# A change to a kernel

A Trainium2 kernel in raw Bass. Each change is traced through the code before it is run; then its result is given, and at the end why.

## The inputs

From the reference program:

~~~python
D_MODEL = 1024
BATCH = 1
SEQ = 256
DEPTH = 1
MEM_LEN = 256
HEAD_DIM = 64
MIX_WIDTH = D_MODEL
DA_WIDTH = MIX_WIDTH // 2
SB_WIDTH = MIX_WIDTH - DA_WIDTH
DA_HEADS = DA_WIDTH // (2 * HEAD_DIM)
DA_V = 2 * HEAD_DIM
SB_HEADS = SB_WIDTH // HEAD_DIM
DA_Q_COLS = DA_HEADS * 2 * HEAD_DIM
DA_K_COLS = DA_HEADS * 2 * HEAD_DIM
DA_V_COLS = DA_HEADS * DA_V
SB_COLS = SB_HEADS * HEAD_DIM
IN_COLS = DA_Q_COLS + DA_K_COLS + DA_V_COLS + 3 * SB_COLS
ROT_DIM = HEAD_DIM // 4
ROPE_THETA = 500000.0
X_HEADS = 4
X_HEAD_DIM = D_MODEL // X_HEADS
D_FF = 4 * D_MODEL
Q_BLOCK = 128
EPS = 1e-6
ROPE_THETA_2 = 10000.0
NORM_EPS = 1e-6
NEG = -1e30
NSA_HEADS = 12
NSA_KV_GROUPS = 3
NSA_HPG = NSA_HEADS // NSA_KV_GROUPS
CMP_BLOCK = 32
CMP_STRIDE = 16
CMP_HIDDEN = 256
SLC_BLOCK = 64
SLC_TOPK = 16
WIN_SIZE = 512
SLC_Q_BLOCK = 64
WIN_Q_BLOCK = 128
DIL_PAIRS = ((128, 1), (512, 4), (2048, 16))
DIL_GROUPS = len(DIL_PAIRS)
DIL_HPG = 4
DIL_HEADS = DIL_GROUPS * DIL_HPG
def setup_inputs(seed=0):
    out = dict(first_inputs(seed))
    for name, value in second_inputs(seed + 1).items():
        if name != "x":
            out[name + "_2"] = value
    return out
def setup_inputs(seed=0):
    import zlib
    import numpy as np
    out = dict(_drawn_inputs(seed))
    spreads = {}
    factors = {'lambda_k1': 3.127,
     'lambda_q2': 3.306,
     'g_subln': 4.834,
     'g_cross': 8.0,
     'g_mem': 8.0,
     'g_mlp': 3.211,
     'norm1_g_2': 7.557,
     'q_norm_a_2': 8.0,
     'k_norm_cmp_2': 8.0,
     'k_norm_slc_2': 8.0,
     'k_norm_win_2': 8.0,
     'cmp_k_pos_2': 5.913,
     'q_norm_b_2': 8.0,
     'k_norm_b_2': 8.0,
     'norm2_g_2': 8.825,
     'cmp_v_pos_2': 6.064}
    for name, (base, spread) in spreads.items():
        noise = np.random.default_rng([zlib.crc32(name.encode()), seed]).standard_normal(out[name].shape)
        drawn = base * np.exp(spread * noise) if base else spread * noise
        out[name] = __import__('jax').numpy.asarray(drawn.astype(out[name].dtype))
    for name, factor in factors.items():
        out[name] = (out[name] * factor).astype(out[name].dtype)
    return out
~~~

## The kernel

This version passes the check below. Parts that the changes do not touch are left out, as marked.

~~~python
import math
from contextlib import ExitStack
import numpy as np
import concourse.bass as bass
from concourse import mybir
D = 1024
S = 256
P = 128
NT = S // P
KT = D // P
HD = 64
EPS = 1e-6
# ... lines 13 to 16 left out
QA, KC, VC, KS, VS, KW, VW, GA, QB, KB, VB, GM = (
# ... lines 18 to 21 left out
C_CS2, C_SN2 = 384, 448
C_CMA, C_CMM = 512, 542
C_KCC, C_KCS = 572, 604
C_INV = 636
C_SMALL = 644
# ... lines 27 to 56 left out
def build(nc, a, out):
# ... lines 58 to 60 left out
    with ctx:
        def sb(name, shape, dt=f32):
            return ctx.enter_context(nc.sbuf_tensor(name, shape, dt))
        def sem(name):
            return ctx.enter_context(nc.semaphore(name))
# ... lines 66 to 72 left out
        gbuf = [sb(f"gain{i}", [P, D]) for i in range(2)]
        cst = sb("cst", [P, C_SMALL])
        mbf = sb("mbf", [P, P + C_ALL - C_SMALL], bf16)
        AR = sb("arena", [P, 16712])
        ST = sb("small", [P, 1710])
# ... lines 78 to 80 left out
        def small(n):
            st_at[0] += n
            assert st_at[0] <= 1710, st_at[0]
            return ST[:, st_at[0] - n:st_at[0]]
        def bank(b, n=1):
            return PS[:, 512 * b:512 * (b + n)]
        ident = cst[:, C_ID:C_ID + P]
        tri = cst[:, C_TRI:C_TRI + P]
        negones = cst[:, C_ONE:C_ONE + P]
        identb = mbf[:, 0:P]
        def maskb(col, n):
            return mbf[:, P + col - C_SMALL:P + col - C_SMALL + n]
# ... lines 93 to 104 left out
        u2 = AR[:, 0:2 * GM].rearrange("p (t c) -> p t c", t=NT)
# ... lines 106 to 111 left out
        kdup = [AR[:, 13896:14664], AR[:, 15048:15816]]
        vcB = AR[:, 13128:13896]
        pc = AR[:, 11592:12360]
        pcT = AR[:, 12360:13128]
        pr2 = [AR[:, 14664 + 512 * i:15176 + 512 * i] for i in range(4)]
# ... lines 117 to 122 stand in the diff
        eps = small(1)
        marks = small(40)
# ... lines 125 to 131 stand in the diff
        lamv = AR[:, 14848:15104]
        lamp = AR[:, 15104:15232]
        lams = small(2)
        lame = small(2)
        nlam = small(1)
        gsub = small(128)
        ss_s, y0_s, rs_s = small(8), small(8), small(8)
        posf = small(2)
        ang = small(32)
        rn = small(32)
# ... lines 142 to 148 stand in the diff
        w2sb = sb("w2sb", [P, 2, 2, 64])
        sgn = small(72)
        smax = small(24)
        cden = small(24)
        dl = [small(24) for _ in range(4)]
        d8 = [small(8) for _ in range(3)]
        cwork = gbuf[0][:, :]
        hx, hu = cwork[:, 0:192], cwork[:, 192:384]
        kva, ksq = cwork[0:15, 0:192], cwork[0:15, 192:384]
        kcd = gbuf[1][0:15, 512:896]
        kcT1, kcT2 = cwork[0:15, 672:736], cwork[0:15, 736:800]
        kvb = cwork[0:15, 800:992]
        kcB = cwork[:, 576:672]
        hrow = cwork[:, 768:1024]
        scb = gbuf[1][:, 512:872]
        raw_loaded = [sem(f"raw_loaded{i}") for i in range(3)]
# ... lines 165 to 168 left out
        hi_done = sem("hi_done")
        lo_done = sem("lo_done")
# ... lines 171 to 176 stand in the diff
        tb_hi = sem("tb_hi")
        tb_evac = sem("tb_evac")
        xn_ready = sem("xn_ready")
        norm_sq = sem("norm_sq")
        norm_used = sem("norm_used")
        src_ready = sem("src_ready")
# ... lines 183 to 204 left out
        sg_sig = sem("sg_sig")
# ... lines 206 to 214 left out
        dve_step = sem("dve_step")
        act_step = sem("act_step")
        res_done = sem("res_done")
        strips, halves = [], []
# ... lines 219 to 250 left out
        MLP1 = len(strips)
        mlp_strips(a["w_up"], a["w_down"], 1, 0)
        IN2 = len(strips)
# ... lines 254 to 264 left out
        MLP2 = len(strips)
# ... lines 266 to 387 left out
        def _(sp):
            sp.dma_start(h[:, :, :], a["x"].rearrange("o (t p) d -> p (o t) d", p=P)).then_inc(x_loaded, 16)
            sp.dma_start(gbuf[0][:, :], gain_src(0)).then_inc(gain_loaded[0], 16)
            sp.dma_start(cst[:, :], a["cst"][:, 0:C_SMALL]).then_inc(cst_loaded, 16)
# ... lines 392 to 404 left out
            for n, (src, size, s) in enumerate(halves):
                if n in W1_AT:
                    sp.wait_ge(norm_used, 4)
# ... lines 408 to 411 left out
                if n in gains_at:
                    g = gains_at[n]
                    sp.wait_ge(norm_used, g - 1)
                    if g == 6:
                        sp.wait_ge(gates_in, 2)
                    sp.dma_start(gbuf[g % 2][:, :], gain_src(g)).then_inc(gain_loaded[g], 16)
# ... lines 418 to 428 left out
                dst = RAW[n % 3][:, 0:size].rearrange("p (k n) -> p k n", k=src.shape[1])
                sp.dma_start(dst, src).then_inc(raw_loaded[n % 3], 16)
                if n == 3:
                    sp.dma_start(memx, a["mem"].rearrange("o (t p) d -> p (o t) d", p=P)).then_inc(mem_loaded, 16)
                    sp.dma_start(gbuf[1][:, :], gain_src(1)).then_inc(gain_loaded[1], 16)
                if n == 4:
                    sp.dma_start(AR[:, 0:C_ALL - C_SMALL], a["cst"][:, C_SMALL:C_ALL]).then_inc(msk_loaded, 16)
# ... lines 436 to 438 left out
            for b in range(4):
                t, c = b // 2, slice(512 * (b % 2), 512 * (b % 2) + 512)
# ... lines 441 to 444 left out
        def _(pool):
            for s in range(NS):
                if s == IN2 + 13:
                    pool.wait_ge(dl_weights, 1)
                    for t in range(NT):
                        o = u2[:, t, 512:1280].rearrange("p (s c) -> p s c", c=64)
                        G = nc.gpsimd
                        G.tensor_tensor(o, o, dl[1][:, 12 * t:12 * t + 12].unsqueeze(2).broadcast_to([P, 12, 64]),
                                        ALU.mult).then_inc(pool_step, 1)
                        pool.wait_ge(pool_step, 2 * t + 1)
                        G.tensor_tensor(u2[:, t, 512:768], u2[:, t, 512:768], u2[:, t, 768:1024],
                                        ALU.add).then_inc(pool_step, 1)
                        pool.wait_ge(pool_step, 2 * t + 2)
                        G.tensor_tensor(xn[:, t, 768:1024], u2[:, t, 512:768], u2[:, t, 1024:1280],
                                        ALU.add).then_inc(dl_mixed, 1)
                for q, n in enumerate(half_of[s]):
                    if s == 0 and q == 1:
                        continue
# ... lines 463 to 470 stand in the diff
                        if i == len(parts) - 1:
                            x.then_inc(lo_done, 1)
        @block.scalar
        def _(act):
            chain = [0]
            def link(ins):
                chain[0] += 1
                ins.then_inc(act_step, 1)
                act.wait_ge(act_step, chain[0])
            def norm_stats(i, src):
                if i == 1:
                    act.wait_ge(norm_used, i)
                junk = AR[:, 4096:5120] if i == 0 else sq_junk
                for t in range(NT):
                    link(nc.scalar.activation(xn[:, t, :] if i == 1 else junk, src[:, t, :], ACT.Square,
                                              accum_out=ss_n[:, 2 * i + t:2 * i + t + 1]))
                c = slice(2 * i, 2 * i + 2)
                link(nc.scalar.activation(nr_n[:, c], ss_n[:, c], ACT.Ln, scale=1.0 / D, bias=eps))
                nc.scalar.activation(y0_n[:, c], nr_n[:, c], ACT.Exp, scale=-0.5).then_inc(norm_sq, 1)
            strip_n = [0]
            def hi(s, part=None):
                assert s == strip_n[0]
                strip_n[0] += part != 0
                if s >= 2 and part != 1:
                    act.wait_ge(strip_done, s - 1)
                for q, n in enumerate(half_of[s]):
                    if part is not None and q != part:
                        continue
                    raw_wait(act, n)
                    for c0, c1 in pieces(q, halves[n][1]):
                        nc.scalar.activation(HI[s % 2][:, 2048 * q + c0:2048 * q + c1], RAW[n % 3][:, c0:c1],
                                             ACT.Copy).then_inc(hi_done, 1)
            tb = [0]
            fill = [0]
            def fill_hi():
                buf, done = FILLS[fill[0]]
                act.wait_ge(strip_done, done)
                for b in range(4):
# ... lines 509 to 512 left out
                    nc.scalar.activation(dst[:, :, P * t:P * t + P], src, ACT.Copy).then_inc(tb_hi, 1)
                    tb[0] += 1
                fill[0] += 1
            def exps(n):
# ... lines 517 to 523 left out
                for i in range(last + 1):
                    c = slice(u["w"] * i, u["w"] * i + u["w"])
                    x = nc.scalar.activation(u["pr"][n % 2][:, c], sc[:, i // per, i % per, :], ACT.Exp,
                                             bias=nm[:, i // per, i % per:i % per + 1],
                                             accum_out=dn[:, i // per, i % per:i % per + 1])
# ... lines 529 to 546 left out
            nc.scalar.activation(lame, lams, ACT.Exp).then_inc(lam_exp, 1)
# ... lines 548 to 557 left out
            for half in range(2):
# ... lines 559 to 568 left out
                for j in js:
                    nc.scalar.activation(sbz[j % 2], sbz[j % 2], ACT.Ln, bias=1.0).then_inc(z_ln, 1)
                if half == 0:
                    act.wait_ge(sub_sq, 1)
                    link(nc.scalar.activation(y0_s, ss_s, ACT.Ln, scale=1.0 / P, bias=eps))
                    nc.scalar.activation(y0_s, y0_s, ACT.Exp, scale=-0.5).then_inc(sub_y0, 1)
                    hi(9, 1)
                for j in (2 * half, 2 * half + 1):
# ... lines 577 to 579 left out
                    nc.scalar.activation(wide(sba[j % 2]), z_bank(j), ACT.Exp).then_inc(z_at, 1)
                hi(10 + half)
            fill_hi()
            hi(12)
            fill_hi()
            hi(13)
            act.wait_ge(src_ready, 1)
            norm_stats(2, h)
            hi(14)
            hi(15)
# ... lines 590 to 592 left out
            hi(16)
            fill_hi()
            hi(17)
            act.wait_ge(src_ready, 2)
            norm_stats(3, h)
            def mlp(base, a0, abuf, before):
                for i in range(2, 16):
                    hi(base + i)
                    for j in range(8):
                        if up_strip(0, j) == i - 2:
                            act.wait_ge(sq_ready, a0 + j + 1)
                            act.wait_ge(strip_done, down_strip(base, j - 2) + 1 if j >= 2 else before)
# ... lines 605 to 635 stand in the diff
            act.wait_ge(ge_arg, 1)
            nc.scalar.activation(hu, hu, ACT.Sigmoid, scale=2.0 * math.sqrt(2.0 / math.pi)).then_inc(ge_sig, 1)
# ... lines 638 to 656 stand in the diff
                if n - U_A in (1, 2):
                    hi(IN2 + 12, n - U_A - 1)
                if n - U_A in (14, 15):
                    hi(IN2 + 13, n - U_A - 14)
                if n == U_N + 2:
                    act.wait_ge(dl_den, 1)
                    nc.scalar.activation(dl[0], dil_den, ACT.Ln).then_inc(dl_ln, 1)
                if n == U_N + 4:
                    act.wait_ge(dl_arg, 1)
                    nc.scalar.activation(dl[1], dl[1], ACT.Exp).then_inc(dl_exp, 1)
            tb[0] = TB_Y2
            fill_hi()
            hi(IN2 + 14)
            act.wait_ge(gates_in, 4)
            for c, w in ((QB, 1536), (QA, 512)):
                nc.scalar.activation(u2[:, :, c:c + w], u2[:, :, c:c + w], ACT.Sigmoid).then_inc(gates_sig, 1)
            hi(IN2 + 15)
            fill_hi()
            hi(IN2 + 16)
# ... lines 676 to 682 stand in the diff
        def _(dve):
            chain = [0]
# ... lines 685 to 687 left out
            def link(ins):
                chain[0] += 1
                ins.then_inc(dve_step, 1)
                dve.wait_ge(dve_step, chain[0])
            def signal(sm, n):
                cell = marks[:, marked[0]:marked[0] + 1]
                marked[0] += 1
                assert marked[0] <= marks.shape[1]
                V.tensor_copy(cell, eps).then_inc(sm, n)
            def newton(r, ss, y0, width):
# ... lines 698 to 703 stand in the diff
                link(V.tensor_tensor(q, q, m, ALU.mult))
                link(V.scalar_tensor_tensor(r, q, 1.5, y0, ALU.add, ALU.mult))
            def bc(ap, shape):
                return ap.broadcast_to(shape)
            tb = [0]
            fill = [0]
            def norm_apply(i, src, dst, into_xn):
                dve.wait_ge(norm_sq, i + 1)
                dve.wait_ge(gain_loaded[i], 16)
                newton(rstd_n[:, 2 * i:2 * i + 2], ss_n[:, 2 * i:2 * i + 2], y0_n[:, 2 * i:2 * i + 2], D)
                for t in range(NT):
                    x = V.scalar_tensor_tensor(dst[:, t, :], src[:, t, :], rstd_n[:, 2 * i + t:2 * i + t + 1],
                                               gbuf[i % 2][:, :], ALU.mult, ALU.mult)
# ... lines 717 to 720 left out
                signal(norm_used, 1)
            def fill_lo():
                buf, done = FILLS[fill[0]]
                dve.wait_ge(strip_done, done)
                for b in range(4):
                    t, kh = b // 2, b % 2
                    dve.wait_ge(tb_hi, 4 * fill[0] + b + 1)
                    c = slice(1024 * kh, 1024 * kh + 1024)
# ... lines 729 to 739 left out
            def evac(s, dst, scale=None, rows=None, rb=False):
                d = strips[s]
# ... lines 742 to 745 left out
                if rows is not None:
                    V.tensor_tensor(dst, src, bc(rows.unsqueeze(2), [P, NT, d["w"]]), ALU.mult).then_inc(evac_done, 1)
                elif rb:
                    V.scalar_tensor_tensor(dst.rearrange("p (c u) -> p c u", u=S),
                                           src.rearrange("p (c u) -> p c u", u=S), scale,
                                           bc(rB.unsqueeze(1), [P, 4, S]), ALU.mult, ALU.mult).then_inc(evac_done, 1)
                elif scale is None:
                    V.tensor_copy(dst, src).then_inc(evac_done, 1)
                else:
                    V.tensor_scalar(dst, src, scale, None, ALU.mult).then_inc(evac_done, 1)
                dve.wait_ge(evac_done, d["evac"])
            def bank_wait(r, b):
                if b < 3:
# ... lines 759 to 764 stand in the diff
                    t, c = b // 2, slice(512 * (b % 2), 512 * (b % 2) + 512)
                    bank_wait(r, b)
                    x = V.tensor_tensor(h[:, t, c], h[:, t, c], bank(b), ALU.add)
                    if gain is None:
                        x.then_inc(res_done, 1)
                        continue
                    link(x)
# ... lines 772 to 777 stand in the diff
            def row_scale(i):
                dve.wait_ge(norm_sq, i + 1)
                newton(rstd_n[:, 2 * i:2 * i + 2], ss_n[:, 2 * i:2 * i + 2], y0_n[:, 2 * i:2 * i + 2], D)
            def broadcast_rstd(i, dst):
                for t in range(NT):
                    x = V.tensor_scalar(diag[:, P * t:P * t + P], ident, rstd_n[:, 2 * i + t:2 * i + t + 1], None,
# ... lines 784 to 789 left out
            V.memset(eps, EPS).then_inc(rope_arg, 1)
# ... lines 791 to 793 left out
            for b in range(4):
                t, c = b // 2, slice(512 * (b % 2), 512 * (b % 2) + 512)
                V.tensor_tensor(xn[:, t, c], h[:, t, c], gbuf[0][:, c], ALU.mult).then_inc(xn_ready, 1)
            signal(norm_used, 1)
            fill_lo()
            for n_hi, raw, c0, c1 in ((2, 0, 1024, 2048), (3, 1, 2048, 4096)):
                dve.wait_ge(hi_done, n_hi)
                V.tensor_tensor(LO[0][:, c0:c1], RAW[raw][:, c0 - 2048 * raw:c1 - 2048 * raw],
                                HI[0][:, c0:c1].bitcast(f32), ALU.subtract).then_inc(lo_first, 1)
# ... lines 803 to 806 left out
            row_scale(0)
            evac(0, u_qa, rows=rstd_n[:, 0:2])
# ... lines 809 to 827 left out
            V.tensor_reduce(lams, lamp.rearrange("p (a c) -> p a c", a=2), AX.X, ALU.add).then_inc(lam_arg, 1)
            def rope1(u):
# ... lines 830 to 833 left out
                sn = bc(sc[:, 0].unsqueeze(2), [P, NT, 8, 8])
# ... lines 835 to 840 left out
                V.tensor_tensor(x2, tmp[2], tmp[3], ALU.add).then_inc(qk_ready, 1)
# ... lines 842 to 870 left out
            def post_diff(n, u):
# ... lines 872 to 877 left out
                V.tensor_tensor(w.rearrange("p (s c) -> p s c", c=P), o,
                                bc(coef[:, 0:k].unsqueeze(2), [P, k, P]), ALU.mult).then_inc(post_done, 1)
# ... lines 880 to 894 left out
            def sub_norm():
                ya = xn[:, :, 0:512]
                link(V.tensor_tensor(sq1.rearrange("p (t c) -> p t c", t=NT), ya, ya, ALU.mult))
                V.tensor_reduce(ss_s, sq1.rearrange("p (s c) -> p s c", c=P), AX.X, ALU.add).then_inc(sub_sq, 1)
# ... lines 899 to 904 left out
            for half in range(2):
                for j in (2 * half, 2 * half + 1):
                    dve.wait_ge(z_ln, j + 1)
                    V.scalar_tensor_tensor(wide(sbz[j % 2]), z_bank(j), 0.0, wide(sbz[j % 2]),
                                           ALU.max, ALU.add).then_inc(z_sp, 1)
# ... lines 910 to 919 left out
            row_scale(2)
            broadcast_rstd(2, bank(7))
            evac(12, qxT[:, 0:1024], 0.0625, rb=True)
            evac(13, qxT[:, 1024:2048], 0.0625, rb=True)
            def post_cross(n, u):
# ... lines 925 to 928 left out
                V.tensor_tensor(y, o, bc(coef[:, 0:k].unsqueeze(2), [P, k, 256]), ALU.mult).then_inc(post_done, 1)
                dve.wait_ge(post_done, n + 1)
                signal(xn_ready, 1)
# ... lines 932 to 935 left out
            residual(15, gbuf[1])
            signal(norm_used, 1)
            fill_lo()
            row_scale(3)
            broadcast_rstd(3, bank(0))
            def activate(j, done, a0, abuf, i=None):
# ... lines 942 to 944 left out
                V.scalar_tensor_tensor(act_q.rearrange("p (c u) -> p c u", u=S),
                                       bank(4 + 2 * (j % 2), 2).rearrange("p (c u) -> p c u", u=S), 0.0,
                                       bc(rB.unsqueeze(1), [P, 4, S]), ALU.max, ALU.mult).then_inc(up_evac, 1)
# ... lines 948 to 951 left out
                dve.wait_ge(a_hi, at(n, 2))
# ... lines 953 to 958 stand in the diff
                if base == MLP1:
# ... lines 960 to 990 stand in the diff
                vb = sqb[:, 0:n].rearrange("p (t m c) -> p t m c", t=NT, c=HD)
                link(V.tensor_tensor(va, x, bc(T1.rearrange("p (t c) -> p t c", t=NT).unsqueeze(2),
                                               [P, NT, heads, HD]), ALU.mult))
                dve.wait_ge(hn_sq, i + 1)
                V.tensor_reduce(ss_h[:, 0:2 * heads], sqb[:, 0:n].rearrange("p (s c) -> p s c", c=HD),
                                AX.X, ALU.add).then_inc(hn_ss, 1)
                dve.wait_ge(hn_ss, i + 1)
                t2c = T2.rearrange("p (t c) -> p t c", t=NT)
                for z in range(2):
                    link(V.tensor_tensor(vb[:, :, :, 32 * z:32 * z + 32], x[:, :, :, 32 - 32 * z:64 - 32 * z],
                                         bc(t2c[:, :, 32 * z:32 * z + 32].unsqueeze(2), [P, NT, heads, 32]), ALU.mult))
                link(V.tensor_tensor(va, va, vb, ALU.add))
                dve.wait_ge(hn_y0, i + 1)
                newton(rs_h[:, 0:2 * heads], ss_h[:, 0:2 * heads], y0_h[:, 0:2 * heads], HD)
                r = bc(rs_h[:, 0:2 * heads].rearrange("p (t m) -> p t m", t=NT).unsqueeze(3), [P, NT, heads, HD])
                for o in outs:
                    link(V.tensor_tensor(o, va, r, ALU.mult))
                signal(hn_done, 1)
            def u2_evac(c):
                evac(IN2 + c, u2[:, :, 512 * c:512 * c + strips[IN2 + c]["w"]], rows=r45)
            def dup_views(buf):
                v = buf.rearrange("p (t g d c) -> p t g d c", t=NT, g=3, d=2)
                return [v[:, :, :, 0, :], v[:, :, :, 1, :]]
# ... lines 1014 to 1022 stand in the diff
            src = bank(4 + tb[0] % 4)
# ... lines 1024 to 1035 left out
                tb[0] += 1
            dve.wait_ge(tb_evac, tb[0])
# ... lines 1038 to 1048 stand in the diff
            dve.wait_ge(tb_done, tb[0] + 1)
            src = bank(4 + tb[0] % 4)[:, 0:256].rearrange("p (h r) -> p h r", h=2)
            p4 = posh.rearrange("p (h v) -> p h v", h=2)
            link(V.tensor_copy(p4, src[:, :, 0:113:112]))
            V.tensor_tensor(hx4, src[:, :, 16:112].rearrange("p h (v m) -> p h v m", v=2),
                            bc(p4.unsqueeze(3), [P, 2, 2, 48]), ALU.add).then_inc(tb_evac, 1)
            tb[0] += 1
# ... lines 1056 to 1067 stand in the diff
            dve.wait_ge(tb_done, tb[0] + 1)
            assert tb[0] + 1 == TB_W2, tb[0]
# ... lines 1070 to 1079 left out
            V.tensor_reduce(ss_h[0:15, 0:3], ksq.rearrange("p (g c) -> p g c", g=3), AX.X, ALU.add).then_inc(kc_ss, 1)
            V.tensor_tensor(ka, k3, bc(kcT1.unsqueeze(1), [15, 3, 64]), ALU.mult)
            for z in range(2):
                V.tensor_tensor(kv[:, :, 32 * z:32 * z + 32], k3[:, :, 32 - 32 * z:64 - 32 * z],
                                bc(kcT2[:, 32 * z:32 * z + 32].unsqueeze(1), [15, 3, 32]), ALU.mult)
# ... lines 1085 to 1087 left out
            link(V.tensor_tensor(kva, kva, kvb, ALU.add))
            dve.wait_ge(kc_y0, 1)
            newton(rs_h[0:15, 0:3], ss_h[0:15, 0:3], y0_h[0:15, 0:3], HD)
            for d in range(2):
                last = V.tensor_tensor(kd[:, :, d], ka, bc(rs_h[0:15, 0:3].unsqueeze(2), [15, 3, HD]), ALU.mult)
            last.then_inc(kc_ready, 1)
# ... lines 1094 to 1102 stand in the diff
            link(V.tensor_copy(kb[0:64, :, 0, 0:15], src[0:64]))
            V.tensor_copy(kb[64:128, :, 1, 0:15], src[64:128]).then_inc(tb_evac, 1)
# ... lines 1105 to 1113 stand in the diff
            cmm = cst[:, C_CMM:C_CMM + 30].rearrange("p (t c) -> p t c", t=NT)
            tb_take(lambda src: V.tensor_tensor(
                s4, src[:, 0:384].rearrange("p (t m c) -> p t m c", t=NT, m=12)[:, :, :, 0:15],
                bc(cma.unsqueeze(2), [P, NT, 12, CMP_N]), ALU.add))
# ... lines 1118 to 1123 stand in the diff
            g4 = sgn.rearrange("p (t m b) -> p t m b", t=NT, b=3)
            c3 = cden.rearrange("p (t m) -> p t m", t=NT)
            link(V.tensor_tensor(c3, c3, g4[:, :, :, 0], ALU.mult))
# ... lines 1127 to 1132 stand in the diff
            signal(pc_ready, 1)
            for b in range(3):
# ... lines 1135 to 1148 left out
            def post_nsa(n, u):
# ... lines 1150 to 1156 left out
                V.tensor_tensor(w.rearrange("p (s c) -> p s c", c=64),
                                bank(7)[:, 0:64 * k].rearrange("p (s c) -> p s c", c=64),
                                bc(coef[:, 0:k].unsqueeze(2), [P, k, 64]), ALU.mult).then_inc(post_done, 1)
# ... lines 1160 to 1162 left out
                for b in range(nb):
                    link(V.tensor_tensor(y, y, wv[:, :, b], ALU.add))
# ... lines 1165 to 1170 left out
            def gate_evac(g):
# ... lines 1172 to 1174 left out
                V.tensor_tensor(u2[:, :, gate_cols[g]:gate_cols[g] + 512], src,
                                bc(r45.unsqueeze(2), [P, NT, 512]), ALU.mult).then_inc(evac_done, 1)
                dve.wait_ge(evac_done, strips[s]["evac"])
# ... lines 1178 to 1184 left out
            def dilation_max():
# ... lines 1186 to 1188 left out
                V.tensor_tensor(lse, lse, bc(d8v[0].unsqueeze(2), [P, NT, 3, 4]), ALU.subtract).then_inc(dl_arg, 1)
# ... lines 1190 to 1214 left out
            for b in range(4):
# ... lines 1216 to 1221 left out
                V.tensor_tensor(xn[:, t, c], xn[:, t, c], gb, ALU.add).then_inc(xn_ready, 1)
# ... lines 1223 to 1231 left out
        def _(pe):
# ... lines 1233 to 1254 left out
            def strip(s, first=0, last=None, fill_waits={}, i=None):
# ... lines 1256 to 1263 left out
                if first == 0:
# ... lines 1265 to 1269 left out
                    elif d["need_evac"]:
                        pe.wait_ge(evac_done, d["need_evac"])
# ... lines 1272 to 1382 left out
            def row_strips(s):
                strip(s, fill_waits={0: tb[0] - 3, 8: tb[0] - 1})
# ... lines 1385 to 1400 left out
            strip(0, fill_waits={0: tb[0] - 2, 8: tb[0]})
# ... lines 1402 to 1414 left out
            pe.wait_ge(evac_done, strips[2]["evac"])
            def hook1(i):
# ... lines 1417 to 1420 left out
                if i == 0:
                    pe.wait_ge(evac_done, strips[5]["evac"])
# ... lines 1423 to 1460 left out
            for half in range(2):
# ... lines 1462 to 1467 left out
                pe.wait_ge(evac_done, strips[7]["evac"])
# ... lines 1469 to 1477 left out
            pe.wait_ge(evac_done, strips[13]["evac"])
# ... lines 1479 to 1486 left out
            strip(IN2, fill_waits={0: tb[0] - 2, 8: tb[0]})
# ... lines 1488 to 1501 left out
            head_T(lambda pair, t: u2[:, t, QA + P * pair:QA + P * pair + P], 6)
            strip(IN2 + 4)
# ... lines 1504 to 1518 left out
            strip(IN2 + 5, 0, 8)
# ... lines 1520 to 1524 left out
            strip(IN2 + 5, 8)
# ... lines 1526 to 1534 left out
            last.then_inc(tb_done, 1)
# ... lines 1536 to 1548 stand in the diff
                for pair in range(6):
                    c = 16 * (12 * t + 2 * pair)
# ... lines 1551 to 1565 stand in the diff
                for q in (2 * b, 2 * b + 1):
                    last = T.matmul(dst[:, 256 * (q % 2):256 * (q % 2) + 256], pcT[:, P * q:P * q + P],
                                    vcB[:, 256 * (q % 3):256 * (q % 3) + 256], start=True, stop=True)
# ... lines 1569 to 1577 stand in the diff
                if k == 0:
                    pe.wait_ge(evac_done, strips[IN2 + 10]["evac"])
                if k < 13:
                    strip(IN2 + 11, 16 * k // 13, 16 * (k + 1) // 13)
                elif 14 <= k < 28:
                    strip(IN2 + 12, 16 * (k - 14) // 14, 16 * (k - 13) // 14)
# ... lines 1584 to 1591 left out
            mlp_products(MLP2, NS)
# ... lines 1593 to 1610 left out
def kernel(**inputs):
# ... lines 1612 to 1617 left out
    for name in _INS:
        v = _np.ascontiguousarray(inputs[name])
        arrays[f"in_{name}"] = v
        aps[name] = nc.dram_tensor(f"in_{name}", v.shape, _mybir.dt.from_np(v.dtype), kind="ExternalInput").ap()
    arrays["in_cst"] = constants()
    aps["cst"] = nc.dram_tensor("in_cst", arrays["in_cst"].shape, _mybir.dt.float32, kind="ExternalInput").ap()
# ... lines 1624 to 1627 left out
~~~

## The check

Each version is built for the chip and then run in the instruction-level simulator with its race detector on. The run must end, and the outputs must be finite and agree with the reference within bounds. A version can fail by a data race, a semaphore race, a deadlock, NaN or inf, wrong values, a read of memory that it has not written, or a refusal by the build. The simulator fills memory that was never written with NaN and refuses most reads of bytes that still belong to an earlier tile.

## Change 1, to the kernel above

~~~diff
--- before.py
+++ after.py
@@ -117,6 +117,7 @@
         ta = AR[:, 14664:16200]
         act_q = AR[:, 14664:15688]
         comb2 = gbuf[1][:, 0:256]
+        hg = u2[:, :, 1024:2048]
         g45 = AR[:, 8520:9544]
         sq_junk = AR[:, 14664:15688]
         sqb = xn[:, :, :].rearrange("p t c -> p (t c)")[:, 0:1536]
@@ -125,7 +126,7 @@
         ss_n, y0_n, nr_n = small(14), small(14), small(14)
         t_nr1, t_nr2 = small(48), small(48)
         rstd_n = small(14)
-        r45 = small(2)
+        r45 = rstd_n[:, 10:12]
         rB, diag = AR[:, 15688:15944], AR[:, 15944:16200]
         den, nmx = small(160), small(160)
         coef = small(4)
@@ -142,7 +143,7 @@
         scs = small(32)
         rp = AR[:, 14336:14848]
         gq = small(6 * 64)
-        T1, T2 = gbuf[1][:, 256:384], gbuf[1][:, 384:512]
+        T12 = [[gbuf[1][:, c:c + 128], gbuf[1][:, c + 128:c + 256]] for c in (256, 0)]
         ss_h, y0_h, rs_h = small(24), small(24), small(24)
         posh = small(4)
         vecs = small(128)
@@ -171,6 +172,7 @@
         lo_first = sem("lo_first")
         w1_loaded = sem("w1_loaded")
         raw_used = sem("raw_used")
+        hg_ready, hg_var, h_scaled = sem("hg_ready"), sem("hg_var"), sem("h_scaled")
         strip_done = sem("strip_done")
         evac_done = sem("evac_done")
         tb_done = sem("tb_done")
@@ -463,8 +465,9 @@
                     parts = pieces(q, halves[n][1])[:1 if s == 0 else 2]
                     for i, (c0, c1) in enumerate(parts):
                         pool.wait_ge(hi_done, 3 * s + 2 * q + i + 1)
-                        for d0 in range(c0, c1, 512):
-                            d1 = min(d0 + 512, c1)
+                        size = 2048 if MLP1 + 2 <= s < IN2 or s >= MLP2 + 2 else 512
+                        for d0 in range(c0, c1, size):
+                            d1 = min(d0 + size, c1)
                             x = nc.gpsimd.tensor_tensor(LO[s % 2][:, 2048 * q + d0:2048 * q + d1], RAW[n % 3][:, d0:d1],
                                                         HI[s % 2][:, 2048 * q + d0:2048 * q + d1].bitcast(f32),
                                                         ALU.subtract)
@@ -605,31 +608,50 @@
                             c = slice(1024 * (j % 2), 1024 * (j % 2) + 1024)
                             nc.scalar.activation(XH[abuf][:, c], act_q, ACT.Copy).then_inc(a_hi, 1)
             mlp(MLP1, 0, 0, MLP1)
+            def squares(i, src, t):
+                link(nc.scalar.activation(sq_junk, src[:, t, :], ACT.Square,
+                                          accum_out=ss_n[:, 2 * i + t:2 * i + t + 1]))
             hi(IN2)
+            act.wait_ge(hg_ready, 2)
+            squares(4, h, 0)
+            squares(5, hg, 0)
             fill_hi()
-            hi(IN2 + 1)
             act.wait_ge(src_ready, 3)
-            norm_stats(4, h)
+            squares(4, h, 1)
+            hi(IN2 + 1, 0)
+            act.wait_ge(hg_ready, 4)
+            squares(5, hg, 1)
+            nc.scalar.activation(lams[:, 0:1], ss_n[:, 11:12], ACT.Copy).then_inc(norm_sq, 1)
+            act.wait_ge(hg_var, 2)
+            link(nc.scalar.activation(nr_n[:, 8:12], t_nr1[:, 0:4], ACT.Ln))
+            nc.scalar.activation(y0_n[:, 8:12], nr_n[:, 8:12], ACT.Exp, scale=-0.5).then_inc(norm_sq, 1)
+            hi(IN2 + 1, 1)
+            act.wait_ge(hg_var, 3)
+            for t in range(NT):
+                nc.scalar.activation(h[:, t, :], hg[:, t, :], ACT.Copy,
+                                     scale=rstd_n[:, 8 + t:9 + t]).then_inc(h_scaled, 1)
             hi(IN2 + 2)
-            act.wait_ge(src_ready, 4)
-            norm_stats(5, h)
-            def head_stats(i, col, heads):
+            def head_squares(i, col, heads):
                 v = sqb[:, 0:128 * heads].rearrange("p (t c) -> p t c", t=NT)
                 if i:
                     act.wait_ge(hn_done, i)
                 nc.scalar.activation(v, u2[:, :, col:col + 64 * heads], ACT.Square).then_inc(hn_sq, 1)
+            def head_roots(i, heads):
                 act.wait_ge(hn_ss, i + 1)
                 m = 2 * heads
                 link(nc.scalar.activation(y0_h[:, 0:m], ss_h[:, 0:m], ACT.Ln, scale=1.0 / HD, bias=eps))
                 nc.scalar.activation(y0_h[:, 0:m], y0_h[:, 0:m], ACT.Exp, scale=-0.5).then_inc(hn_y0, 1)
             hi(IN2 + 3)
             act.wait_ge(evac_done, strips[IN2 + 1]["evac"])
-            head_stats(0, QA, 12)
+            head_squares(0, QA, 12)
+            head_roots(0, 12)
             hi(IN2 + 4)
             hi(IN2 + 5)
             act.wait_ge(evac_done, strips[IN2 + 3]["evac"])
-            head_stats(1, KS, 3)
-            head_stats(2, KW, 3)
+            head_squares(1, KS, 3)
+            head_roots(1, 3)
+            head_squares(2, KW, 3)
+            head_roots(2, 3)
             hi(IN2 + 6)
             nc.scalar.activation(sgn.rearrange("p (t c) -> p t c", t=NT), u2[:, :, GA:GA + 36],
                                  ACT.Sigmoid).then_inc(sg_sig, 1)
@@ -638,19 +660,21 @@
             act.wait_ge(tb_done, TB_W2)
             act.wait_ge(hid_ready, 1)
             nc.scalar.activation(ksq, bank(4 + (TB_W2 - 1) % 4)[0:15, 0:192], ACT.Square).then_inc(kc_sq, 1)
-            hi(IN2 + 7)
             act.wait_ge(kc_ss, 1)
             link(nc.scalar.activation(y0_h[0:15, 0:3], ss_h[0:15, 0:3], ACT.Ln, scale=1.0 / HD, bias=eps[0:15, :]))
             nc.scalar.activation(y0_h[0:15, 0:3], y0_h[0:15, 0:3], ACT.Exp, scale=-0.5).then_inc(kc_y0, 1)
+            hi(IN2 + 7)
             act.wait_ge(evac_done, strips[IN2 + 5]["evac"])
-            head_stats(3, QB, 12)
+            head_squares(3, QB, 12)
+            head_roots(3, 12)
             hi(IN2 + 8)
-            act.wait_ge(evac_done, strips[IN2 + 6]["evac"])
-            head_stats(4, KB, 12)
-            hi(IN2 + 9)
-            hi(IN2 + 10)
             act.wait_ge(cs_arg, 1)
             nc.scalar.activation(scb[:, :], scb[:, :], ACT.Exp).then_inc(cs_exp, 1)
+            act.wait_ge(evac_done, strips[IN2 + 6]["evac"])
+            head_squares(4, KB, 12)
+            hi(IN2 + 9)
+            head_roots(4, 12)
+            hi(IN2 + 10)
             hi(IN2 + 11)
             for n in range(U_A, NU):
                 exps(n)
@@ -676,7 +700,7 @@
             hi(MLP2)
             fill_hi()
             hi(MLP2 + 1)
-            act.wait_ge(src_ready, 5)
+            act.wait_ge(src_ready, 4)
             norm_stats(6, h)
             mlp(MLP2, 8, 1, MLP2)
         @block.vector
@@ -698,6 +722,23 @@
                 n = ss.shape[1]
                 p = ss.shape[0]
                 m, q = t_nr1[0:p, 0:n], t_nr2[0:p, 0:n]
+                if n <= 3:
+                    cols = [(m[:, i:i + 1], q[:, i:i + 1], r[:, i:i + 1], ss[:, i:i + 1], y0[:, i:i + 1])
+                            for i in range(n)]
+                    for mi, qi, ri, si, yi in cols:
+                        V.tensor_scalar(mi, si, 1.0 / width, EPS, ALU.mult, ALU.add).then_inc(dve_step, 1)
+                        V.tensor_scalar(qi, yi, yi, -0.5, ALU.mult, ALU.mult).then_inc(dve_step, 1)
+                    chain[0] += 2 * n
+                    for mi, qi, ri, si, yi in cols:
+                        dve.wait_ge(dve_step, chain[0])
+                        V.tensor_scalar(qi, qi, mi, 1.5, ALU.mult, ALU.add).then_inc(dve_step, 1)
+                    chain[0] += n
+                    for mi, qi, ri, si, yi in cols:
+                        dve.wait_ge(dve_step, chain[0])
+                        V.tensor_scalar(ri, qi, yi, None, ALU.mult).then_inc(dve_step, 1)
+                    chain[0] += n
+                    dve.wait_ge(dve_step, chain[0])
+                    return
                 V.tensor_scalar(m, ss, 1.0 / width, EPS, ALU.mult, ALU.add).then_inc(dve_step, 1)
                 chain[0] += 1
                 link(V.scalar_tensor_tensor(q, y0, -0.5, y0, ALU.mult, ALU.mult))
@@ -759,6 +800,9 @@
                     dve.wait_ge(bank_done, 3 * r + b + 1)
                 else:
                     dve.wait_ge(strip_done, BANKED[r] + 1)
+            def scaled_copy(b):
+                t, c = b // 2, slice(512 * (b % 2), 512 * (b % 2) + 512)
+                V.tensor_tensor(hg[:, t, c], h[:, t, c], gbuf[0][:, c], ALU.mult).then_inc(hg_ready, 1)
             def residual(s, gain):
                 r = BANKED.index(s)
                 for b in range(4):
@@ -772,6 +816,8 @@
                     if b == 0 and s in GAIN_OF:
                         dve.wait_ge(gain_loaded[GAIN_OF[s]], 16)
                     V.tensor_tensor(xn[:, t, c], h[:, t, c], gain[:, c], ALU.mult).then_inc(xn_ready, 1)
+                    if s == IN2 - 1 and b in (1, 2):
+                        scaled_copy(b - 1)
                 if gain is not None:
                     signal(evac_done, 1)
                     signal(src_ready, 1)
@@ -953,6 +999,25 @@
                 c = slice(1024 * (j % 2), 1024 * (j % 2) + 1024)
                 V.tensor_tensor(XL[abuf][:, c], act_q, XH[abuf][:, c].bitcast(f32), ALU.subtract).then_inc(a_lo, 1)
                 dve.wait_ge(a_lo, at(n, 2))
+            cs2 = cst[:, C_CS2:C_CS2 + 64].rearrange("p (t f) -> p t f", t=NT)
+            sn2 = cst[:, C_SN2:C_SN2 + 64].rearrange("p (t f) -> p t f", t=NT)
+            def head_tables(i):
+                T1, T2 = T12[i % 2]
+                g = gq[:, 64 * i:64 * i + 64]
+                t1 = T1.rearrange("p (t h f) -> p t h f", t=NT, h=2)
+                t2 = T2.rearrange("p (t h f) -> p t h f", t=NT, h=2)
+                V.tensor_tensor(t1, bc(cs2.unsqueeze(2), [P, NT, 2, 32]),
+                                bc(g.rearrange("p (h f) -> p h f", h=2).unsqueeze(1), [P, NT, 2, 32]), ALU.mult)
+                V.scalar_tensor_tensor(t2[:, :, 0], sn2, -1.0, bc(g[:, 32:64].unsqueeze(1), [P, NT, 32]),
+                                       ALU.mult, ALU.mult)
+                link(V.tensor_tensor(t2[:, :, 1], sn2, bc(g[:, 0:32].unsqueeze(1), [P, NT, 32]), ALU.mult))
+            def kc_tables():
+                gk = gq[0:15, 320:384]
+                cc, sn = cst[0:15, C_KCC:C_KCC + 32], cst[0:15, C_KCS:C_KCS + 32]
+                V.tensor_tensor(kcT1.rearrange("p (h f) -> p h f", h=2), bc(cc.unsqueeze(1), [15, 2, 32]),
+                                gk.rearrange("p (h f) -> p h f", h=2), ALU.mult)
+                V.scalar_tensor_tensor(kcT2[:, 0:32], sn, -1.0, gk[:, 32:64], ALU.mult, ALU.mult)
+                link(V.tensor_tensor(kcT2[:, 32:64], sn, gk[:, 0:32], ALU.mult))
             def mlp(base, a0, abuf):
                 for j in (0, 1):
                     activate(j, up_strip(base, j) + 1, a0, abuf)
@@ -960,31 +1025,50 @@
                     dve.wait_ge(gain_loaded[4], 16)
                     dve.wait_ge(gain_loaded[5], 16)
                     link(V.tensor_tensor(g45, gbuf[0][:, :], gbuf[1][:, :], ALU.mult))
+                    head_tables(0)
+                    head_tables(1)
                 with dve.Fori(0, MLP_TURNS) as i:
                     for j in (2, 3):
                         activate(j, up_strip(base, j) + 1, a0, abuf, i)
             mlp(MLP1, 0, 0)
             residual(IN2 - 1, g45)
             fill_lo()
-            row_scale(4)
+            scaled_copy(2)
+            scaled_copy(3)
+            signal(norm_used, 2)
+            kc_tables()
+            dve.wait_ge(norm_sq, 5)
+            m4, v5 = t_nr1[:, 0:2], t_nr1[:, 2:4]
             for t in range(NT):
-                link(V.scalar_tensor_tensor(h[:, t, :], h[:, t, :], rstd_n[:, 8 + t:9 + t], gbuf[0][:, :],
-                                            ALU.mult, ALU.mult))
-            signal(src_ready, 1)
-            signal(norm_used, 2)
-            row_scale(5)
-            link(V.tensor_tensor(r45, rstd_n[:, 8:10], rstd_n[:, 10:12], ALU.mult))
-            cs2 = cst[:, C_CS2:C_CS2 + 64].rearrange("p (t f) -> p t f", t=NT)
-            sn2 = cst[:, C_SN2:C_SN2 + 64].rearrange("p (t f) -> p t f", t=NT)
-            def head_norm(i, col, heads, gain, outs):
-                g = gq[:, 64 * gain:64 * gain + 64]
-                t1 = T1.rearrange("p (t h f) -> p t h f", t=NT, h=2)
-                t2 = T2.rearrange("p (t h f) -> p t h f", t=NT, h=2)
-                link(V.tensor_tensor(t1, bc(cs2.unsqueeze(2), [P, NT, 2, 32]),
-                                     bc(g.rearrange("p (h f) -> p h f", h=2).unsqueeze(1), [P, NT, 2, 32]), ALU.mult))
-                link(V.scalar_tensor_tensor(t2[:, :, 0], sn2, -1.0, bc(g[:, 32:64].unsqueeze(1), [P, NT, 32]),
-                                            ALU.mult, ALU.mult))
-                link(V.tensor_tensor(t2[:, :, 1], sn2, bc(g[:, 0:32].unsqueeze(1), [P, NT, 32]), ALU.mult))
+                V.tensor_scalar(m4[:, t:t + 1], ss_n[:, 8 + t:9 + t], 1.0 / D, EPS, ALU.mult, ALU.add).then_inc(dve_step, 1)
+            chain[0] += 2
+            dve.wait_ge(dve_step, chain[0])
+            for t in range(NT):
+                V.tensor_scalar(t_nr2[:, t:t + 1], m4[:, t:t + 1], EPS, None, ALU.mult).then_inc(dve_step, 1)
+            chain[0] += 2
+            dve.wait_ge(dve_step, chain[0])
+            for t in range(NT):
+                V.tensor_scalar(v5[:, t:t + 1], ss_n[:, 10 + t:11 + t], 1.0 / D, t_nr2[:, t:t + 1],
+                                ALU.mult, ALU.add).then_inc(hg_var, 1)
+            dve.wait_ge(hg_var, 2)
+            dve.wait_ge(norm_sq, 6)
+            cols = [[x[:, i:i + 1] for x in (t_nr1, t_nr2, y0_n[:, 8:12], rstd_n[:, 8:12])] for i in range(4)]
+            for mi, qi, yi, ri in cols:
+                V.tensor_scalar(qi, yi, yi, -0.5, ALU.mult, ALU.mult).then_inc(dve_step, 1)
+            chain[0] += 4
+            dve.wait_ge(dve_step, chain[0])
+            for mi, qi, yi, ri in cols:
+                V.tensor_scalar(qi, qi, mi, 1.5, ALU.mult, ALU.add).then_inc(dve_step, 1)
+            chain[0] += 4
+            dve.wait_ge(dve_step, chain[0])
+            for mi, qi, yi, ri in cols:
+                last = V.tensor_scalar(ri, qi, yi, None, ALU.mult)
+                last.then_inc(dve_step, 1)
+            chain[0] += 4
+            dve.wait_ge(dve_step, chain[0])
+            signal(hg_var, 1)
+            def head_norm(i, col, heads, outs):
+                T1, T2 = T12[i % 2]
                 x = u2[:, :, col:col + 64 * heads].rearrange("p t (m c) -> p t m c", c=HD)
                 n = 128 * heads
                 va = ta[:, 0:n].rearrange("p (t m c) -> p t m c", t=NT, c=HD)
@@ -1014,9 +1098,11 @@
             u2_evac(0)
             u2_evac(1)
             x = u2[:, :, QA:QA + 768].rearrange("p t (m c) -> p t m c", c=HD)
-            head_norm(0, QA, 12, 0, [x])
+            head_norm(0, QA, 12, [x])
+            dve.wait_ge(h_scaled, NT)
             u2_evac(2)
             signal(at_ready, 1)
+            head_tables(2)
             u2_evac(3)
             pos = [kcx[:, c:c + 32].rearrange("p (y z) -> p y z", z=2)[:, :, 0] for c in (0, 1792)]
             dve.wait_ge(tb_done, tb[0] + 1)
@@ -1038,11 +1124,11 @@
             signal(at_ready, 1)
             for b in range(3):
                 tb_take(lambda src: V.tensor_scalar(qT[:, 512 * b:512 * b + 512], src, 0.125, None, ALU.mult))
-            head_norm(1, KS, 3, 1, dup_views(kdup[0]))
-            head_norm(2, KW, 3, 2, dup_views(kdup[1]))
+            head_norm(1, KS, 3, dup_views(kdup[0]))
             u2_evac(4)
             tb_take(lambda src: V.tensor_copy(hrow, src[:, 0:256]))
             signal(kc_ready, 1)
+            head_norm(2, KW, 3, dup_views(kdup[1]))
             V.memset(vcB, 0.0)
             V.memset(kcB, 0.0)
             hx4 = hx.rearrange("p (h v m) -> p h v m", h=2, v=2)
@@ -1056,12 +1142,8 @@
             dve.wait_ge(tb_evac, tb[0])
             link(V.scalar_tensor_tensor(hu, hx, 0.044715, hx, ALU.mult, ALU.mult))
             V.scalar_tensor_tensor(hu, hu, 1.0, hx, ALU.add, ALU.mult).then_inc(ge_arg, 1)
-            gk = gq[0:15, 320:384]
-            cc, sn = cst[0:15, C_KCC:C_KCC + 32], cst[0:15, C_KCS:C_KCS + 32]
-            V.tensor_tensor(kcT1.rearrange("p (h f) -> p h f", h=2), bc(cc.unsqueeze(1), [15, 2, 32]),
-                            gk.rearrange("p (h f) -> p h f", h=2), ALU.mult)
-            V.scalar_tensor_tensor(kcT2[:, 0:32], sn, -1.0, gk[:, 32:64], ALU.mult, ALU.mult)
-            link(V.tensor_tensor(kcT2[:, 32:64], sn, gk[:, 0:32], ALU.mult))
+            head_tables(3)
+            head_tables(4)
             dve.wait_ge(ge_sig, 1)
             V.tensor_tensor(hx, hx, hu, ALU.mult).then_inc(hid_ready, 1)
             u2_evac(5)
@@ -1094,9 +1176,6 @@
             dve.wait_ge(kc_ready, 2)
             for b in range(3):
                 tb_take(lambda src: V.tensor_copy(kT[:, 512 * b:512 * b + 512], src))
-            x = u2[:, :, QB:QB + 768].rearrange("p t (m c) -> p t m c", c=HD)
-            head_norm(3, QB, 12, 3, [x])
-            u2_evac(6)
             dve.wait_ge(tb_done, tb[0] + 1)
             src = bank(4 + tb[0] % 4)[:, 0:48].rearrange("p (g c) -> p g c", g=3)[:, :, 0:15]
             kb = kcB.rearrange("p (g z c) -> p g z c", g=3, z=2)
@@ -1105,9 +1184,9 @@
             tb[0] += 1
             dve.wait_ge(tb_evac, tb[0])
             signal(kc_ready, 1)
-            head_norm(4, KB, 12, 4, [u2[:, :, KB:KB + 768].rearrange("p t (m c) -> p t m c", c=HD)])
-            u2_evac(7)
-            dve.wait_ge(sg_sig, 1)
+            x = u2[:, :, QB:QB + 768].rearrange("p t (m c) -> p t m c", c=HD)
+            head_norm(3, QB, 12, [x])
+            u2_evac(6)
             s4 = scb[:, :].rearrange("p (t m c) -> p t m c", t=NT, m=12)
             s3 = scb[:, :].rearrange("p (s c) -> p s c", c=CMP_N)
             cma = cst[:, C_CMA:C_CMA + 30].rearrange("p (t c) -> p t c", t=NT)
@@ -1118,6 +1197,7 @@
             link(V.tensor_reduce(smax, s3, AX.X, ALU.max))
             V.tensor_tensor(s3, s3, bc(smax.unsqueeze(2), [P, 24, CMP_N]), ALU.subtract).then_inc(cs_arg, 1)
             link(V.memset(pc, 0.0))
+            dve.wait_ge(sg_sig, 1)
             dve.wait_ge(cs_exp, 1)
             link(V.tensor_reduce(cden, s3, AX.X, ALU.add))
             link(V.reciprocal(cden, cden))
@@ -1127,6 +1207,8 @@
             link(V.tensor_tensor(s4, s4, bc(cmm.unsqueeze(2), [P, NT, 12, CMP_N]), ALU.mult))
             V.tensor_tensor(pc.rearrange("p (s c) -> p s c", c=32)[:, :, 0:15], s3,
                             bc(cden.unsqueeze(2), [P, 24, CMP_N]), ALU.mult).then_inc(pc_ready, 1)
+            u2_evac(7)
+            head_norm(4, KB, 12, [u2[:, :, KB:KB + 768].rearrange("p t (m c) -> p t m c", c=HD)])
             u2_evac(8)
             tb_take(lambda src: V.tensor_copy(pcT[:, 0:512], src))
             tb_take(lambda src: V.tensor_copy(pcT[:, 512:768], src[:, 0:256]))
@@ -1536,13 +1618,13 @@
             pe.wait_ge(hn_done, 3)
             kd = [b.rearrange("p (t g c) -> p t g c", t=NT, g=3) for b in kdup]
             head_T(lambda pair, t: kd[pair // 3][:, t, pair % 3, :], 6)
-            strip(IN2 + 6)
+            strip(IN2 + 6, 0, 8)
             pe.wait_ge(kc_ready, 2)
             dst = tb_bank()
             for g in range(3):
                 last = T.transpose(dst[:, 16 * g:16 * g + 15], kcd[:, P * g:P * g + P], ident[0:15, 0:15])
             last.then_inc(tb_done, 1)
-            strip(IN2 + 7)
+            strip(IN2 + 6, 8)
             pe.wait_ge(kc_ready, 3)
             dst = tb_bank()
             for t in range(NT):
@@ -1551,15 +1633,15 @@
                     last = T.matmul(dst[:, c:c + 32], qT[:, 256 * pair + P * t:256 * pair + P * t + P],
                                     kcB[:, 32 * (pair // 2):32 * (pair // 2) + 32], start=True, stop=True)
             last.then_inc(tb_done, 1)
+            strip(IN2 + 7)
             strip(IN2 + 8)
-            strip(IN2 + 9)
             pe.wait_ge(pc_ready, 1)
             for lo4, hi4 in ((0, 4), (4, 6)):
                 dst = tb_bank()
                 for q in range(lo4, hi4):
                     last = T.transpose(dst[:, P * (q - lo4):P * (q - lo4) + P], pc[:, P * q:P * q + P], ident)
                 last.then_inc(tb_done, 1)
-            strip(IN2 + 10, 0, 8)
+            strip(IN2 + 9)
             pe.wait_ge(pc_ready, 2)
             dsts = [tb_bank() for _ in range(3)]
             for b, dst in enumerate(dsts):
@@ -1569,9 +1651,10 @@
                 last.then_inc(tb_done, 1)
             pe.wait_ge(hn_done, 4)
             head_T(lambda pair, t: u2[:, t, QB + P * pair:QB + P * pair + P], 6)
-            strip(IN2 + 10, 8)
+            strip(IN2 + 10, 0, 8)
             pe.wait_ge(hn_done, 5)
             head_T(lambda pair, t: u2[:, t, KB + P * pair:KB + P * pair + P], 6)
+            strip(IN2 + 10, 8)
             pe.wait_ge(tb_evac, tb[0])
             def hook2(i):
                 k = i - U_A
~~~

### Trace

1. The diff, in order.
 - New `hg = u2[:, :, 1024:2048]`.
 - `r45` becomes `rstd_n[:, 10:12]`.
 - `T1, T2` become two pairs in `gbuf[1]`, at columns 256:512 and 0:256.
 - Semaphores `hg_ready`, `hg_var` and `h_scaled` are added.
 - Pool pieces grow to 2048 in some strips.
 - ACT: `squares`, two `norm_sq` increments, a scaled copy into `h`, `head_stats` split in two, softmax exp moved, `src_ready` 5 becomes 4.
 - DVE: column-wise `newton`; `scaled_copy`; `head_tables`; `kc_tables`, called early instead of beside `ge_arg`; a fused norm 4/5 block; head norms 2, 3 and 4 moved.
 - PE: strips IN2+6 to IN2+10 reordered around the transposes.

2. Does `hg` collide with u2 evacuation? `u2_evac(0)` and `u2_evac(1)` write columns 0:512 and 512:1024. `hg` starts at 1024, and `u2_evac(2)` writes 1024:1536 only after `dve.wait_ge(h_scaled, NT)`. Both ACT copies have then read `hg` and written `h`, so this closes. Whether `hg` is clear of MLP1's `XH`/`XL` during the last down strip depends on omitted lines.

3. Are the `hg_ready` counts right? `residual` at b=1 calls `scaled_copy(0)` and at b=2 calls `scaled_copy(1)`, giving 2. Row tile 0 is columns 0:512 and 512:1024, which is what `squares(5, hg, 0)` needs. Copies 2 and 3 bring the count to 4 before `squares(5, hg, 1)`. Each copy follows its residual add: b=1 and b=2 have linked the adds for blocks 0 and 1, `src_ready` follows all four.

4. Norm counts: norms 0 to 3 leave `norm_sq` at 4. The `lams` copy, issued after linked squares, makes 5, and the linked Ln then Exp makes 6. DVE waits 5 and 6. `norm_stats(6, h)` then makes 7, matching `row_scale`'s i+1. `src_ready` loses one signal, matched by the wait of 4. `marks` loses one signal and gains `hg_var`'s third increment, so it stays level.

5. The norm arithmetic: with m = mean(h²)+EPS and rs4 near m^-1/2, the second variance is rs4²·mean(hg²)+EPS. The combined factor rs4·rs5 is (mean(hg²)+EPS·m)^-1/2. The code forms exactly `ss_n[10+t]/D + EPS*m4`. `rstd_n[:, 10:12]` is therefore already the product, and `r45` may alias it. The column waits add 2, 2, then 4, 4, 4, matching their increments. `ss_n[:, 10+t]` is complete by `norm_sq` 5.

6. Head tables: tables 0 and 1 use columns 256:512 and 0:256 of `gbuf[1]`, after the linked `g45` product has read that gain. Table 2 reuses pair 0 after `head_norm(0)`. Tables 3 and 4 reuse pairs 1 and 0 after head norms 1 and 2. Each `head_norm` ends with linked products, and the last table write is linked. No pair is overwritten while still needed. The load that fills `gq` is in omitted lines.

7. Could the reordered tail deadlock? PE finishes strip IN2+6 after `kc_ready` 2, then waits `kc_ready` 3, signalled before `head_norm(3)`. ACT reaches `hi(IN2 + 8)` with strip IN2+6 done, then takes `cs_arg`. DVE gets there after `u2_evac(6)`, which needs only IN2+6. `cs_exp` releases `pc_ready`; `u2_evac(7)` needs strip IN2+7, which PE runs before waiting for `pc_ready`. `head_norm(4)` needs `hi(IN2 + 9)` to pass, which needs strip IN2+7 done. `head_roots(4)` then needs `hn_ss` 5, which DVE supplies after `hn_sq` 5. The tb order is three kT takes, kcB, scores, then pc on both sides. No cycle appears.

8. Where does the early `kc_tables()` put its results, and do they survive? The layout is:
 - `kcT1, kcT2 = cwork[0:15, 672:736], cwork[0:15, 736:800]`
 - `hrow = cwork[:, 768:1024]`
 - `cwork = gbuf[0][:, :]`
 `kcT2` and `hrow` share columns 768:800 on partitions 0 to 14. Those columns are `kcT2[:, 32:64]`.

9. Order before the change: `tb_take(lambda src: V.tensor_copy(hrow, ...))` came first. PE then took `hrow` through its transposes, DVE consumed the result into `hx`, and only after that did DVE write `kcT2`. Overlap was harmless because `hrow` was dead.

10. Order now: `kc_tables()` runs after `signal(norm_used, 2)`. It writes `kcT2[:, 32:64] = sn * gk[:, 0:32]`. Much later `V.tensor_copy(hrow, src[:, 0:256])` covers all 128 partitions and columns 768:1024, destroying those 32 columns on all 15 rows. The old table code is removed, replaced by `head_tables(3)` and `head_tables(4)`, which touch only `gbuf[1]`. No printed line rebuilds `kcT2`.

11. The reader: in the `for z in range(2)` loop at z=1, `kv[:, :, 32:64]` is `k3[:, :, 0:32]` times `kcT2[:, 32:64]`. It now multiplies by compression hidden-row values instead of sin times gain. z=0 uses columns 736:768, still sound, and `kcT1` at 672:736 is sound. The product is added into `kva`, scaled, copied to `kcd`, transposed into `kcB` and multiplied by `qT` for the compressed scores.

12. Is it a race or a stale read instead? Table write, `hrow` write and table read all sit on DVE in program order, with `link` and semaphore waits between them, and the bytes are written and finite. The gain 6 DMA into `gbuf[0]` also waits for `gates_in` 2. So the result is a silent wrong operand. `k_norm_cmp_2` is scaled by 8, so the compressed logits are large and sensitive, and the second half of every rotated key changes.

13. Forecast: the overwrite of `kcT2[:, 32:64]` happens on every schedule and reaches the output through the softmaxed, gated compressed branch. The remaining doubt is the omitted placement of `XH`/`XL` against `hg`, which is only possible. Finite wrong values should come first.

Verdict before the run: it gives wrong values (chance of passing: 4 in 100).

### Result

The version failed with a data race.

~~~text
RaceCondition: Single-core race (core 0)
WRITE(gain0) without proper synchronization with prior op READ(gain0) which is DVE instruction #266, but this WRITE is only synchronized with DVE instructions through #258.
Prior Instruction I-2341 : DVE TensorTensor out=[dt.float32@arena_set+5796:[[16712, 128], [1, 512]]] in=[dt.float32@h_set+1536:[[2048, 128], [1, 512]], dt.float32@gain0_set+512:[[1024, 128], [1, 512]]] op=AluOpType.mult  update:S[hg_ready]++1
Current Instruction I-2343 : DVE TensorTensor out=[dt.float32@gain0_set+672:[[1024, 15], [1, 64]]] in=[dt.float32@cst_set+572:[[644, 15], [0, 2], [1, 32]], dt.float32@small_set+1092:[[1710, 15], [1, 64]]] op=AluOpType.mult 
~~~

## Trying a fix

The message sets the prior read of `gain0` by DVE #266 at column 512 (`scaled_copy(3)`, counted on `hg_ready`) against the current I-2343, the `kcT1` write of `kc_tables()` at column 672. Its columns 672:736 lie inside 512:1024, and no DVE wait on `hg_ready` or anything after it stands between them, so the writer is covered only through #258. The early `kc_tables()` call set it off. A wait alone would leave a second fault: `hrow` covers columns 768:1024 and overwrites `kcT2[:, 32:64]`. With the shared columns kept, the tables must be written after both those reads and the life of `hrow`. Moving the call to the old place, before `head_tables(3)`, supplies both: `norm_sq` 5 follows ACT's wait for `hg_ready` 4, and the linked `hx` work follows the last `hrow` read.

~~~diff
--- before.py
+++ after.py
@@ -1037,5 +1037,4 @@
             scaled_copy(3)
             signal(norm_used, 2)
-            kc_tables()
             dve.wait_ge(norm_sq, 5)
             m4, v5 = t_nr1[:, 0:2], t_nr1[:, 2:4]
@@ -1143,4 +1142,5 @@
             link(V.scalar_tensor_tensor(hu, hx, 0.044715, hx, ALU.mult, ALU.mult))
             V.scalar_tensor_tensor(hu, hu, 1.0, hx, ALU.add, ALU.mult).then_inc(ge_arg, 1)
+            kc_tables()
             head_tables(3)
             head_tables(4)
~~~

The table writes now come after DVE has waited for `norm_sq` 5, which covers all four `scaled_copy` reads, and after `hrow` is dead, as in the passing kernel. The patch changes no semaphore count and no space total. The remaining risk is another fault later in the reordered head norms or strips, which the early stop hid; the counts and waits traced there close, so a pass is the likelier end. Chance of passing: 78 in 100.

The patched version passed the check.

The pass confirms that the late call orders the table writes after the gain reads and after `hrow` is dead; the patched version was not run on a chip. The patch cures the race and the `hrow` overlap that it hid. It gives up the early placement of `kc_tables()`, one part of the change, and adds no wait. The overlap's effect on the outputs was never run by itself.

## Why change 1 failed

The deciding rule comes from the message: an overwrite on the same engine, here DVE, needs a wait or an explicit drain that covers the earlier read. `signal(norm_used, 2)` gives none, since it is a copy into `marks` with no DVE wait between it and the table write. The second fault has a rule of its own: a value kept in scratch must not share columns with a buffer that is written between the value's own write and its last read.

In the kernel before the change, the `g45` product and the norm 4 products into `h`, the printed reads of the gain in `gbuf[0]` from MLP1 up to the tables, were linked, and the tables were written much later, after further waits.

The Trainium skill's VectorE page says that DRAIN does not make a same-engine read after write safe, and that a semaphore or one DVE op in between removed the stale read. Here a write follows a read, and the copy of `signal(norm_used, 2)` lies between them. The runs shown therefore do not tell whether a chip would get wrong data from this pair.

The trace in hindsight. Step 12 went wrong. It asked about a race for the table write, the `hrow` write, the table read and the gain 6 DMA, and did not test the `gbuf[0]` reads just before the new call. Step 3 had counted `hg_ready` to 4, but all the printed waits on it are ACT's. Step 10 even placed `kc_tables()` after `signal(norm_used, 2)` without asking what orders it behind `scaled_copy(3)`. The aliases `cwork = gbuf[0][:, :]` and `kcT1` at 672:736, against a read of 512:1024, showed the conflict.

Steps 8 to 11 hold as code reading: `kcT2` at 736:800 meets `hrow` at 768:1024. That second fault exists in the failing version, though its effect on the output was not run. The patched version keeps the shared columns but writes the tables after `hrow` is dead, as before the change. The forecast ranked this fault first although the race is met earlier.

To carry over. When scratch writes that alias a gain buffer are moved up behind its last readers, find the wait on the writing engine that covers each reader, even on the same engine. Then check that no later buffer shares the scratch columns before they are read.
